# A change to a kernel

A Trainium2 kernel in raw Bass. Each change is traced through the code before it is run; then its result is given, and at the end why.

## The inputs

From the reference program:

~~~python
D_MODEL = 1024
BATCH = 1
SEQ = 512
DEPTH = 1
N_META = 16
EPS = 1e-6
ATT_HEADS = 8
ATT_HEAD_DIM = 64
ATT_WIDTH = ATT_HEADS * ATT_HEAD_DIM
Q_BLOCK = 128
HGRN_HEADS = 8
HGRN_K = 128
HGRN_V = 128
HGRN_KEY_WIDTH = HGRN_HEADS * HGRN_K
HGRN_WIDTH = HGRN_HEADS * HGRN_V
HGRN_CHUNK = 64
N_GROUPS = 4
EXPERTS_PER_GROUP = 8
N_EXPERTS = N_GROUPS * EXPERTS_PER_GROUP
TOP_K = 2
EXPERT_FF = 512
MOE_BLOCK = 128
IN_SIZES = (ATT_WIDTH, ATT_WIDTH, ATT_WIDTH, ATT_HEADS, HGRN_KEY_WIDTH, HGRN_KEY_WIDTH, HGRN_WIDTH, HGRN_WIDTH, D_MODEL, D_MODEL)
IN_WIDTH = sum(IN_SIZES)
D_FF = 2816
FOURIER_GROUPS = 8
FOURIER_GROUP_DIM = 64
D_FOURIER = FOURIER_GROUPS * FOURIER_GROUP_DIM
D_SCONV = 512
SCONV_WIDTH = 3
DN_HEADS = 4
DN_HEAD_DIM = 128
D_DN = DN_HEADS * DN_HEAD_DIM
DN_CONV_WIDTH = 3
CHUNK = 64
N_BRANCH = 3
PROJ_SIZES = (D_FOURIER, 3 * D_SCONV, 3 * D_DN, D_DN, 2 * DN_HEADS, 2 * DN_HEADS, N_BRANCH * D_MODEL)
_drawn_inputs = setup_inputs
def setup_inputs(seed=0):
    out = dict(first_inputs(seed))
    for name, value in second_inputs(seed + 1).items():
        if name != "x":
            out[name + "_2"] = value
    return out
def setup_inputs(seed=0):
    import zlib
    import numpy as np
    out = dict(_drawn_inputs(seed))
    spreads = {}
    factors = {'hgrn_norm_w': 3.416, 'b_router_group': 6.093, 'b_router_expert': 4.662, 'dn_norm_2': 3.91}
    for name, (base, spread) in spreads.items():
        noise = np.random.default_rng([zlib.crc32(name.encode()), seed]).standard_normal(out[name].shape)
        drawn = base * np.exp(spread * noise) if base else spread * noise
        out[name] = jnp.asarray(drawn.astype(out[name].dtype))
    for name, factor in factors.items():
        out[name] = (out[name] * factor).astype(out[name].dtype)
    return out
~~~

## The kernel

This version passes the check below. Parts that the changes do not touch are left out, as marked.

~~~python
from contextlib import ExitStack
import numpy as np
import concourse.bass as bass
from concourse import mybir
F32 = mybir.dt.float32
F32R = mybir.dt.float32r
I32 = mybir.dt.int32
U32 = mybir.dt.uint32
ALU = mybir.AluOpType
ACT = mybir.ActivationFunctionType
AX = mybir.AxisListType.X
MUL, ADD, SUB, MAX = ALU.mult, ALU.add, ALU.subtract, ALU.max
D, NM, S, L = 1024, 16, 512, 528
HF = 264
FF, NE, EFF = 2816, 32, 512
# ... lines 16 to 33 left out
    at, n = {}, 0
    for name, w in widths.items():
        at[name] = n
# ... lines 37 to 85 left out
    def next(self):
        self.n += 1
        return self.sem
# ... lines 89 to 91 left out
    def at(self, n):
        return self.sem, self.base + n
    def last(self):
        return self.sem, self.base + self.n
# ... lines 96 to 110 left out
    def dve(self, name):
        return self.take("dve", name)
# ... lines 113 to 125 left out
class K:
    def __init__(self, nc, a, out):
        self.nc, self.a, self.out = nc, a, out
        self.P, self.V, self.A, self.G, self.SP = nc.tensor, nc.vector, nc.scalar, nc.gpsimd, nc.sync
        self.sig = Signals(nc)
        self.ps = nc.alloc_psum_tensor("ps", [128, 8, 512], F32).ap()
# ... lines 132 to 145 left out
        self.uT, self.ul = self.both("uT", [128, 8, L])
        self.sq, self.rb = sb("sq", [128, 2, L]), sb("rb", [128, L])
        self.fin, self.eps2 = sb("fing", [128, 2, 8]), sb("eps2", [128, 1])
        self.ones, self.eps, self.warm = sb("o1", [128, 128]), sb("eps", [128, 1]), sb("warm", [128, 1])
# ... lines 150 to 153 left out
        at = -(-self.nc.sbuf_base // 32) * 32
        x = st.enter_context(self.nc.sbuf_tensor(name, shape, F32)).ap() if st else self.sb(name, shape)
        return x, self.nc.alloc_sbuf_tensor_at(name + "r", shape, F32R, offset=at).ap()
    def at(self, name, shape, offset, dt=F32):
        return self.nc.alloc_sbuf_tensor_at(name, shape, dt, offset=offset).ap()
    def high(self, st, name):
        self.uh = st.enter_context(self.nc.sbuf_tensor(name, [128, 8, L], F32R)).ap()
    def mm(self, out, lhsT, rhs, start, stop):
        return self.P.matmul(out, lhsT, rhs, start=start, stop=stop, skip_group_check=True)
# ... lines 163 to 179 left out
    def pair(self, n=3):
# ... lines 181 to 207 left out
    def chunk(self, i):
# ... lines 209 to 220 left out
def split(r0, r1):
# ... lines 222 to 263 left out
        sig = k.sig
# ... lines 265 to 312 left out
        k.A.activation(rb, rb, ACT.Exp, scale=-0.5).then_inc(self.root.next(), 1)
# ... lines 314 to 318 left out
        k.V.scalar_tensor_tensor(out=out[:, m, self.r0:L], in0=x[:, m, self.r0:L], scalar=w[m],
                                 in1=k.rb[:, 0:self.n], op0=MUL, op1=MUL).then_inc(self.scaled.next(), 1)
# ... lines 321 to 330 left out
        sig = k.sig
# ... lines 332 to 342 left out
        k.V.scalar_tensor_tensor(out=self.lo[:, m, c], in0=k.hT[:, m, c], scalar=self.gains[m],
                                 in1=self.hi[:, m, c].bitcast(F32), op0=MUL, op1=SUB).then_inc(self.parts.low.next(), 1)
# ... lines 345 to 372 left out
        k.A.activation(rb, rb, ACT.Exp, scale=-0.5).then_inc(self.root.next(), 1)
class Split:
    def __init__(self, k, name):
        self.k, self.place, self.size, self.before = k, [], [], {}
        self.cast, self.rest, self.used = k.sig.act("cast" + name), k.sig.dve("rest" + name), k.sig.pe("used" + name)
# ... lines 378 to 393 left out
    def rest_dve(self, i):
        if i < len(self.place):
            self.k.V.wait_ge(*self.cast.at(i + 1))
            high, low = self.halves(i)
# ... lines 398 to 403 left out
        self.before[i] = j
# ... lines 405 to 413 left out
        self.k, self.high, self.low = k, k.sig.act("high" + name), k.sig.dve("low" + name)
# ... lines 415 to 418 left out
        V, h = self.k.V, h.bitcast(F32)
# ... lines 420 to 454 left out
    def dve(self, read, W):
        k = self.k
        W.rest_dve(0)
        W.rest_dve(1)
        for m in range(10):
            if m < 8:
                self.n.scale_dve(k.hT, [k.vec["mix"][:, i:i + 1] for i in range(8)], k.uT, m, k.ld_h[m // 2].last())
            if m >= 2:
                self.n.low_dve(self.parts, m - 2, read.at(m - 1))
# ... lines 464 to 472 left out
        self.prob, self.probT = sb("P", [128, 3, L]), sb("PT", [128, 3, 5, 128])
        self.sm = sb("sm", [128, 3, 4])
        sig = k.sig
# ... lines 476 to 486 left out
        self.bank = {}
# ... lines 488 to 494 left out
        k, P = self.k, self.k.P
# ... lines 496 to 529 left out
        P = k.P
# ... lines 531 to 538 left out
        k, P = self.k, self.k.P
# ... lines 540 to 553 left out
        k, P = self.k, self.k.P
# ... lines 555 to 562 left out
        k, P = self.k, self.k.P
# ... lines 564 to 577 left out
        k, A = self.k, self.k.A
# ... lines 579 to 584 left out
        A.activation(f1, f1, ACT.Exp, scale=-1.0).then_inc(g.next(), 1)
        A.wait_ge(*g.last())
        A.activation(f1, f1, ACT.Ln, bias=1.0).then_inc(g.next(), 1)
# ... lines 588 to 611 left out
        k, A, i = self.k, self.k.A, p % 2
# ... lines 613 to 628 left out
        k, V = self.k, self.k.V
# ... lines 630 to 669 left out
        k, V, i = self.k, self.k.V, p % 2
# ... lines 671 to 687 left out
        sig = k.sig
        self.prod = sig.pe("bprod")
        self.sigm, self.mixed = sig.act("bsigm"), sig.dve("bmixed")
        self.part, self.chunk, self.bank = {}, {}, {}
# ... lines 692 to 695 left out
        self.chunk[m] = k.loads
        k.load(k.a["w_oa"][m, :, 1024:1536], 512, self.prod.at(m + 1))
    def pe(self, m, pair):
        k, P = self.k, self.k.P
# ... lines 700 to 719 left out
        k, A, i = self.k, self.k.A, self.part[m]
# ... lines 721 to 729 left out
    def dve(self, m):
        k, V = self.k, self.k.V
        self.W.ahead_dve(self.part[m])
        for _ in range(11):
            yield 1
        V.wait_ge(*self.sigm.at(m + 1))
        V.wait_ge(*self.prod.at(m + 1))
        if m == 0:
            V.wait_ge(*k.spilled.last())
        V.scalar_tensor_tensor(out=k.hT[:, m, NM:L], in0=self.gt[:, m % 2, :], scalar=1.0,
                               in1=k.ps[:, self.bank["prod", m], :], op0=ADD, op1=MUL).then_inc(self.mixed.next(), 1)
# ... lines 741 to 752 left out
class Hgrn:
# ... lines 754 to 764 left out
        sig = k.sig
# ... lines 766 to 779 left out
        self.bank = {}
# ... lines 781 to 786 left out
    def row(self):
# ... lines 788 to 814 left out
    def product_pe(self, n, h, r0, free):
        k, W = self.k, self.W
        wh, wl = W.halves_pe(self.part[n, h])
        self.bank[n, h] = b = self.pair()
        for t in range(8):
            for p, (w, x) in enumerate(((wh, k.uh), (wh, k.ul), (wl, k.uh))):
                for j, (c0, c1) in enumerate(split(r0, L)):
                    ins = k.mm(k.ps[:, b + j, 0:c1 - c0], w[t], x[:, t, c0:c1], t == 0 and p == 0, t == 7 and p == 2)
            if t < 7:
                yield 1
        ins.then_inc(W.used.next(), 1)
        k.give((b, b + 1), free.at(h + 1))
        yield 1
    def project_pe(self, h):
        k, P = self.k, self.k.P
# ... lines 830 to 841 left out
        k, P, i = self.k, self.k.P, h % 2
# ... lines 843 to 866 left out
    def output_pe(self, h, beat):
        k, P, i, i3 = self.k, self.k.P, h % 2, h % 3
# ... lines 869 to 887 left out
        if beat == 6:
            self.bank["sum", h] = b = self.row()
            P.wait_ge(*self.o_sq.at(h + 1))
            k.mm(k.ps[:, b, :], k.ones, k.sq[:, 0, 0:S], True, True).then_inc(self.sum.next(), 1)
            k.give((b,), self.o_log.at(h + 1))
    def act(self):
        A, lbv = self.k.A, self.lbv
# ... lines 895 to 921 left out
    def project_act(self, h):
        k, A, i, i3 = self.k, self.k.A, h % 2, h % 3
# ... lines 924 to 938 left out
        A.copy(two(self.vd), k.wide(self.bank["v", h])).then_inc(self.vd_out.next(), 1)
# ... lines 940 to 946 left out
        A.copy(self.vv[0:NM, i3, 0, :], k.ps[0:NM, b + 1, 0:128]).then_inc(self.v_out.next(), 1)
        yield 1
    def level_act(self, h, n):
        A, i = self.k.A, h % 2
# ... lines 951 to 962 left out
    def turn_act(self, h):
        k, A, i = self.k, self.k.A, h % 2
        A.wait_ge(*self.kturn.at(h + 1))
        A.copy(self.kdt[:, i, 1:5, :].rearrange("p a c -> p (a c)"), k.ps[:, 4, :])
        A.copy(self.kdt[0:NM, i, 0, :], k.ps[0:NM, 5, 0:128]).then_inc(self.kdt_out.next(), 1)
    def output_act(self, h, n):
        k, A, i = self.k, self.k.A, h % 2
# ... lines 970 to 982 left out
    def dve(self):
        k, V = self.k, self.k.V
        l0, l1 = k.vec["lb"][:, 0:8], k.vec["lb"][:, 8:16]
        m, x0, x1 = (self.lbv[:, j, :] for j in range(3))
        lb = self.lb
        V.tensor_tensor(m, l0, l1, MAX).then_inc(lb.next(), 1)
        V.wait_ge(*lb.last())
        V.tensor_tensor(x0, l0, m, SUB).then_inc(lb.next(), 1)
        V.tensor_tensor(x1, l1, m, SUB).then_inc(lb.next(), 1)
        V.wait_ge(*self.lbe.at(2))
        V.tensor_tensor(x1, x0, x1, ADD).then_inc(lb.next(), 1)
        V.wait_ge(*lb.last())
        V.reciprocal(x1, x1).then_inc(lb.next(), 1)
        V.wait_ge(*lb.last())
        V.tensor_tensor(x0, x0, x1, MUL).then_inc(lb.next(), 1)
        V.wait_ge(*lb.last())
        V.tensor_scalar(self.omv, x0, -1.0, 1.0, MUL, ADD).then_inc(lb.next(), 1)
        V.tensor_scalar(self.hn, k.vec["hn"], 0.5, None, MUL).then_inc(lb.next(), 1)
        fill = Fill()
        for h in range(10):
            fill.rest += ([self.project_dve(h)] if h < 8 else []) + [self.branch.dve(m) for m in BESIDE[h]]
            for n in range(8 if h else 0):
                if h == 9 and n in (4, 5):
                    self.ahead.rest_dve(n - 4)
                if h < 9:
                    self.level_dve(h - 1, n)
                fill(STEPS[h][0])
                if h >= 2:
                    self.output_dve(h - 2, n)
                fill(STEPS[h][1])
            fill(1000)
    def project_dve(self, h):
        k, V, W, i = self.k, self.k.V, self.W, h % 2
# ... lines 1016 to 1040 left out
    def level_dve(self, h, n):
        k, V, i = self.k, self.k.V, h % 2
        bb, kd = self.bb[:, i, :], self.kd[:, i, :]
        hs = 64 >> n
        if n < 7:
# ... lines 1046 to 1051 left out
            V.tensor_tensor(d3[:, :, 0:hs], ref, B[:, :, 0:hs], SUB).then_inc(self.d_sub.next(), 1)
            V.tensor_tensor(d3[:, :, hs:2 * hs], B[:, :, hs:2 * hs], ref, SUB).then_inc(self.d_sub.next(), 1)
        if n == 0:
            V.wait_ge(*self.E_out.at(h + 1))
            V.tensor_tensor(self.qe[:, i, :], self.q[:, i, :], self.E[:, i, NM:L], MUL).then_inc(self.qe_out.next(), 1)
            late = bb[:, NM:L].rearrange("p (c x) -> p c x", c=4)
            V.tensor_tensor(kd[:, NM:L].rearrange("p (c x) -> p c x", c=4),
                            late[:, :, 127:128].to_broadcast([128, 4, 128]), late, SUB).then_inc(self.kd_sub.next(), 1)
            V.tensor_tensor(kd[:, 0:NM], bb[:, NM - 1:NM].to_broadcast([128, NM]), bb[:, 0:NM], SUB).then_inc(
# ... lines 1061 to 1093 left out
        k, V, i, i3 = self.k, self.k.V, h % 2, h % 3
# ... lines 1095 to 1114 left out
class MixOut:
# ... lines 1116 to 1120 left out
        sig = k.sig
# ... lines 1122 to 1125 left out
        self.bank = {}
    def product_pe(self, i, xh, xl, r0, first, free):
        k = self.k
        w = self.W.halves_pe(i)
        self.bank[i] = b = k.pair()
        linear3(k, b, w, tiles(xh, 8), tiles(xl, 8), r0, r0 + S, first).then_inc(self.W.used.next(), 1)
        k.give((b, b + 1), free)
# ... lines 1133 to 1159 left out
        k, A, W = self.k, self.k.A, self.W
# ... lines 1161 to 1181 left out
    def dve(self):
        k, V, W = self.k, self.k.V, self.W
        for m in range(8):
            i = m % 2
            W.ahead_dve(2 * m)
            if m == 0:
                for x in range(8):
                    self.po.low_dve(self.oh[:, x, :], self.oH[:, x, :], self.oL[:, x, :], x)
            W.ahead_dve(2 * m + 1)
            V.wait_ge(*W.used.at(2 * m + 2))
            V.wait_ge(*self.sigm.at(m + 1))
            V.scalar_tensor_tensor(out=self.gt[:, i, :], in0=self.gt[:, i, :], scalar=1.0,
                                   in1=k.ps[:, self.bank[2 * m + 1], :], op0=ADD, op1=MUL).then_inc(
                self.gated.next(), 1)
            V.wait_ge(*self.gated.last())
            V.tensor_tensor(k.hT[:, m, NM:L], self.gt[:, i, :], k.hT[:, m, NM:L], ADD).then_inc(self.mixed.next(), 1)
        for m in range(8):
            self.pm.low_dve(k.hT[:, m, NM:L], k.uh[:, m, NM:L], k.ul[:, m, NM:L], m, W.used.at(16), scale=0.5)
        for m in range(8):
            W.ahead_dve(16 + m)
            V.wait_ge(*W.used.at(17 + m))
            if m == 0:
                V.wait_ge(*self.back.at(16))
            V.tensor_tensor(k.hT[:, m, NM:L], self.oh[:, m, :], k.ps[:, self.bank[16 + m], :], ADD).then_inc(
                self.h_out.next(), 1)
            if m >= 2:
                self.nrm.gather_dve(m - 1)
        self.nrm.gather_dve(7)
    def pool(self):
        k, G = self.k, self.k.G
        G.wait_ge(*self.po.low.at(8))
# ... lines 1213 to 1265 left out
class Route:
# ... lines 1267 to 1275 left out
        self.tokens, self.pair, self.gates = sb("rtok", [64, NOV]), sb("rpair", [128, NE // 2]), sb("rgates", [128, NBLK])
        self.row, self.rt = sb("rrow", [128, S]), sb("rroot", [128, 4])
# ... lines 1278 to 1287 left out
        sig = k.sig
# ... lines 1289 to 1297 left out
        self.rows = [sig.pdma(f"rows{i}") for i in range(4)]
        self.cleared = sig.pool("cleared")
        self.bank = {}
    def pe(self):
        k, P = self.k, self.k.P
# ... lines 1303 to 1348 left out
        A, ps, b = self.k.A, self.k.ps, self.bank["row", i]
# ... lines 1350 to 1353 left out
    def act(self):
        k, A = self.k, self.k.A
        self.norm.root_act()
        A.wait_ge(*self.tturn.at(1))
        A.copy(self.rt, k.ps[:, self.bank["lturn"] + 1, 0:4]).then_inc(self.rooted.next(), 1)
# ... lines 1359 to 1370 left out
    def pool(self):
        k, G = self.k, self.k.G
        G.dma_start(k.hT[:, :, 0:NM], k.a["m2T"]).then_inc(k.ld_m2.landing(), 16)
        for i in range(4):
            G.wait_ge(*self.rowed.at(2 * i + 2))
            G.dma_start(k.vrow[128 * i:128 * i + 128, :], self.sent[:, i, :]).then_inc(self.rows[i].landing(), 16)
        G.wait_ge(*self.rturn.at(4))
        G.memset(self.xg, 0.0).then_inc(self.cleared.next(), 1)
    def first_dve(self, out, eq, w):
        V, s, m = self.k.V, self.step, self.s[:, 3, 0:4]
# ... lines 1381 to 1385 left out
        V.tensor_tensor(out, eq, m.unsqueeze(2).to_broadcast(list(eq.shape)), ALU.is_equal).then_inc(s.next(), 1)
    def dve(self):
        k, V, mix, iota = self.k, self.k.V, self.mix, self.k.con["io"]
        for j in range(8):
            V.tensor_scalar(self.row[:, 64 * j:64 * j + 64], iota, 64.0 * j, None, ADD)
        V.tensor_scalar(self.io, iota, -1.0, 64.0, MUL, ADD).then_inc(self.step.next(), 1)
        V.wait_ge(*self.norm.root.at(1))
        for h, lgT in enumerate((self.lgT, self.lgT2)):
            V.wait_ge(*mix.logits.at(7 + h))
            p = slice(64 * h, 64 * h + 36)
            V.tensor_tensor(lgT, k.ps[p, mix.lg_bank, :], k.rb[p, 0:S], MUL).then_inc(self.lg_out.next(), 1)
        self.choose_dve()
        self.place_dve()
    def choose_dve(self):
        k, V, s = self.k, self.k.V, self.step
# ... lines 1401 to 1408 left out
        row = lambda x, n: x[:, 0:n].unsqueeze(1).to_broadcast([128, 4, n])
# ... lines 1410 to 1413 left out
        V.tensor_tensor(gd, gl, up(gm, 4), SUB).then_inc(self.gdiff.next(), 1)
        V.tensor_tensor(gx, gl, up(gm, 4), ALU.is_equal).then_inc(s.next(), 1)
# ... lines 1416 to 1429 left out
        V.tensor_tensor(e2, ee, up(v1, 32), ALU.is_equal).then_inc(s.next(), 1)
        self.first_dve(oh[:, 0], e2, row(down, 32))
        V.wait_ge(*s.last())
        V.scalar_tensor_tensor(out=ee, in0=oh[:, 0], scalar=-BIG, in1=ee, op0=MUL, op1=ADD).then_inc(s.next(), 1)
# ... lines 1434 to 1436 left out
        V.tensor_tensor(e2, ee, up(v2, 32), ALU.is_equal).then_inc(s.next(), 1)
        self.first_dve(oh[:, 1], e2, row(down, 32))
        V.tensor_tensor(v2, v2, v1, SUB).then_inc(self.vdiff.next(), 1)
# ... lines 1440 to 1455 left out
    def expert_dve(self):
        k, V, s = self.k, self.k.V, self.step
        prod = k.sq[:, 1, 0:256].rearrange("p (j e) -> p j e", j=8)
        V.tensor_tensor(prod, self.oh.rearrange("p k a e -> p (k a) e"),
                        k.con["io"][:, 0:32].unsqueeze(1).to_broadcast([128, 8, 32]), MUL).then_inc(s.next(), 1)
        V.wait_ge(*s.last())
        V.tensor_reduce(self.s[:, 7, :], prod, AX, ADD).then_inc(s.next(), 1)
    def place_dve(self):
        k, V, s = self.k, self.k.V, self.step
# ... lines 1465 to 1467 left out
        edge = self.row[:, 64:512:64]
        prod = k.sq[:, 0, 0:256].rearrange("p (k a e) -> p k a e", k=2, a=4)
# ... lines 1470 to 1476 left out
        V.tensor_tensor(prod, oh, k.ps[:, b, 0:128].rearrange("p (a e) -> p a e", a=4).unsqueeze(1).to_broadcast(
# ... lines 1478 to 1481 left out
        V.tensor_reduce(f(6), prod.rearrange("p k a e -> p (k a) e"), AX, ADD).then_inc(s.next(), 1)
        V.wait_ge(*s.last())
        V.tensor_tensor_scan(end, k.ones[:, 0:32], nob, 0.0, MUL, ADD).then_inc(s.next(), 1)
# ... lines 1485 to 1487 left out
        V.tensor_tensor(nob, end, nob, SUB).then_inc(s.next(), 1)
        V.tensor_reduce(f(9), past, AX, ADD).then_inc(s.next(), 1)
        V.wait_ge(*s.last())
        V.tensor_tensor(prod.rearrange("p k a e -> p (k a) e"), oh.rearrange("p k a e -> p (k a) e"),
                        nob.unsqueeze(1).to_broadcast([128, 8, 32]), MUL).then_inc(s.next(), 1)
        V.scalar_tensor_tensor(out=f(6), in0=f(9), scalar=-64.0, in1=f(6), op0=MUL, op1=ADD).then_inc(s.next(), 1)
        V.wait_ge(*s.last())
        V.tensor_reduce(f(8), prod.rearrange("p k a e -> p (k a) e"), AX, ADD).then_inc(s.next(), 1)
        V.tensor_tensor(self.R, iota.unsqueeze(1).to_broadcast([128, 8, 64]), f(6).unsqueeze(2).to_broadcast([128, 8, 64]),
                        ALU.is_equal)
# ... lines 1498 to 1500 left out
        V.scalar_tensor_tensor(out=f(11), in0=f(11), scalar=NE - 1.0, in1=f(7), op0=ADD, op1=SUB).then_inc(s.next(), 1)
        V.wait_ge(*s.last())
        V.scalar_tensor_tensor(out=f(10), in0=f(9), scalar=1.0, in1=f(11), op0=ALU.min, op1=MUL).then_inc(s.next(), 1)
# ... lines 1504 to 1506 left out
        V.tensor_tensor(here.rearrange("p k a n -> p (k a) n"), iota[:, 0:NBLK].unsqueeze(1).to_broadcast([128, 8, NBLK]),
                        f(10).unsqueeze(2).to_broadcast([128, 8, NBLK]), ALU.is_equal).then_inc(s.next(), 1)
# ... lines 1509 to 1516 left out
        V.tensor_scalar(self.idx, k.ps[:, b, 0:NE // 2], -1.0, float(S), MUL, ADD).then_inc(self.indexed.next(), 1)
        V.tensor_scalar(self.pair, k.ps[:, b, 0:NE // 2], -1.0, float(S), MUL, ADD).then_inc(self.given.next(), 1)
# ... lines 1519 to 1529 left out
        V.tensor_scalar(self.ov[:, 1:1 + NOV], self.ovf, NE - 1.0, None, ALU.min).then_inc(self.blocks.next(), 1)
        V.tensor_copy(self.ov[:, 0:1], end[0:1, 31:32]).then_inc(self.blocks.next(), 1)
class Experts:
    def __init__(self, k, st, route, more, free, nxt, ahead):
        self.nxt, self.ahead = nxt, ahead
        self.k, self.route, self.xg, self.idx = k, route, route.xg, route.idx
        sb = lambda name, shape, dt=F32: st.enter_context(k.nc.sbuf_tensor(name, shape, dt)).ap()
        self.more = more
        k.lend(*k.both("rmore", [128, more, SLOT], st), *free)
        self.xT, self.hT, self.ac = route.xT, route.hT, route.ac
        self.to = sb("eto", [128, 2, S], F32R)
        y, r = (x.rearrange("p a c -> p (a c)") for x in (k.uT, k.ul))
        part = lambda x, j: x[:, 1024 * j:1024 * j + 1024]
        self.yb, self.yl, self.yh = [part(y, j) for j in (0, 1)], [part(r, j) for j in (0, 1)], [part(r, j) for j in (2, 3)]
        self.chunk0 = k.loads
        sig = k.sig
        self.got = [sig.pdma(f"got{i}") for i in range(3)]
        self.xturn, self.hturn, self.into, self.outof = sig.pe("xturn"), sig.pe("hturn"), sig.pe("into"), sig.pe("outof")
# ... lines 1548 to 1554 stand in the diff
    def chunk_out(self, e):
        return self.chunk0 + (6 * e + 8 if e < NE - 1 else 6 * e + 4)
# ... lines 1557 to 1565 stand in the diff
            if e < NE:
                for c in range(4):
                    k.load(k.a["w_ein"][e, c], 2048, self.into.at(4 * e + c + 1))
            if e:
                for c in range(2):
                    k.load(k.a["w_eout"][e - 1, c], 2048, self.outof.at(2 * (e - 1) + c + 1))
        k.take_back(self.more)
    def pe(self):
        self.rows_pe(0)
# ... lines 1575 to 1599 stand in the diff
        k.mm(k.ps[:, b, :], self.yl[q % 2][:, c], self.to[:, q % 2, :], False, True).then_inc(self.comb.next(), 1)
        k.give((b,), self.added.at(n + 1))
    def rows_pe(self, e):
        k, b = self.k, self.bank("x", e)
        k.take(b)
        q, p = e // 2, slice(64 * (e % 2), 64 * (e % 2) + 64)
        k.P.wait_ge(*self.got[q % 3].at(16 * (q // 3 + 1)))
        for x in range(8):
# ... lines 1608 to 1614 stand in the diff
        for c in range(n):
            w = k.chunk(chunk + c)
            k.P.wait_ge(*k.there(chunk + c))
            for y in range(2):
                t = 2 * c + y
                for h in range(2):
# ... lines 1621 to 1628 stand in the diff
        k.take(b)
        k.P.wait_ge(*self.prod.at(e + 1))
        for x in range(4):
            ins = k.P.transpose(k.ps[:, b, 64 * x:64 * x + 64], self.ac[64:128, e % 2, 128 * x:128 * x + 128],
                                k.ident[64:128, 64:128])
        ins.then_inc(self.hturn.next(), 1)
        k.give((b,), self.h_out.at(e + 1))
    def act(self):
        k, A = self.k, self.k.A
        self.rows_act(0)
        for e in range(NE + 1):
            if e + 1 < NE:
# ... lines 1641 to 1643 left out
            if e < NE:
# ... lines 1645 to 1648 left out
                A.activation(self.ac[64:128, e % 2, :], k.ps[0:64, self.bank("in", e), :], ACT.Silu).then_inc(
                    self.silu.next(), 1)
            if e == NE:
                for i in range(3):
                    self.ahead.cast_act(i)
            if e:
                q, p = (e - 1) // 2, 64 * ((e - 1) % 2)
                A.wait_ge(*self.outof.at(2 * e))
                if q >= 2:
# ... lines 1658 to 1664 stand in the diff
    def rows_act(self, e):
        k, A = self.k, self.k.A
        A.wait_ge(*self.xturn.at(e + 1))
        if e >= 2:
            A.wait_ge(*self.into.at(4 * (e - 1)))
        A.copy(self.xT[:, e % 2].rearrange("p a c -> p (a c)"), k.ps[:, self.bank("x", e), :]).then_inc(
            self.x_out.next(), 1)
    def dve(self):
# ... lines 1673 to 1680 stand in the diff
                    V.wait_ge(*self.outof.at(2 * (e - 2)))
                V.tensor_copy(self.hT[:, (e - 1) % 2].rearrange("p a c -> p (a c)"),
                              k.ps[:, self.bank("h", e - 1), 0:256]).then_inc(self.h_out.next(), 1)
            if e < NE:
                h = self.ac[64:128, e % 2, :]
# ... lines 1686 to 1697 stand in the diff
                    self.y_dve.next(), 1)
                if p:
                    V.tensor_scalar(self.to[:, q % 2, :], self.route.row, pair[:, q:q + 1], None, ALU.is_equal).then_inc(
                        self.ones.next(), 1)
# ... lines 1702 to 1707 stand in the diff
        if n >= 8:
            k.V.wait_ge(*self.added.at(n - 7))
        k.V.tensor_tensor(h, h, k.ps[:, self.bank("to", n), :], ADD).then_inc(self.added.next(), 1)
    def first_pool(self):
        self.k.G.wait_ge(*self.route.cleared.at(1))
        self.k.G.wait_ge(*self.route.indexed.at(1))
        for q in range(3):
            self.gather_pool(q)
    def pool(self):
        k, G = self.k, self.k.G
        for q in range(3, NE // 2):
# ... lines 1719 to 1725 left out
class Overflow:
    def __init__(self, k, st, route):
        self.k, self.route, self.idx, self.ov = k, route, route.more, route.ov
# ... lines 1729 to 1731 left out
        self.hT, self.yb = sb("ovhT", [128, 4, 64]), sb("ovy", [64, D])
        self.tk, self.gt, self.to = sb("ovt", [64, 1]), sb("ovg", [64, 1]), sb("ovto", [64, S])
        sem = lambda n: Sig(k.nc.alloc_semaphore("over_" + n), 0, n)
        self.turned, self.into, self.outof = sem("turned"), sem("into"), sem("outof")
# ... lines 1736 to 1738 left out
    def run(self, count, *before):
        k, nc = self.k, self.k.nc
        with nc.If(count > 0):
# ... lines 1742 to 1744 left out
            with nc.Fori(0, NOV) as j:
                with nc.If(j < count):
                    e = k.SP.value_load(self.ov[0:1, bass.ds(j + 1, 1)], min_val=0, max_val=NE - 1)
# ... lines 1748 to 1756 left out
                    for s in (self.turned, self.into, self.outof, self.picked, self.moved, self.gated, self.summed,
# ... lines 1758 to 1775 left out
    def pe(self):
        k, P = self.k, self.k.P
# ... lines 1778 to 1794 left out
        for c in range(2):
# ... lines 1796 to 1800 left out
            ins.then_inc(self.outof.next(), 1)
        P.wait_ge(*self.summed.at(2))
        for m in range(8):
            ins = k.mm(k.ps[:, m, :], self.yb[:, 128 * m:128 * m + 128], self.to, True, True)
        ins.then_inc(self.spread.next(), 1)
    def act(self):
        k, A = self.k, self.k.A
        A.wait_ge(*self.into.at(4))
        A.activation(self.hb[:, 0, :], k.ps[0:64, 1, :], ACT.Silu).then_inc(self.silu.next(), 1)
    def dve(self, j):
        k, V = self.k, self.k.V
        V.memset(self.xg, 0.0).then_inc(self.picked.next(), 1)
        V.tensor_copy(self.ix, self.idx[:, bass.ds(j, 1)]).then_inc(self.picked.next(), 1)
        V.tensor_copy(self.tk, self.route.tokens[:, bass.ds(j, 1)]).then_inc(self.picked.next(), 1)
        V.tensor_copy(self.gt, self.route.gates[0:64, bass.ds(j + NE, 1)]).then_inc(self.picked.next(), 1)
        V.wait_ge(*self.turned.at(1))
        V.tensor_copy(self.xT.rearrange("p a c -> p (a c)"), k.ps[:, 0, :]).then_inc(self.moved.next(), 1)
        V.wait_ge(*self.silu.at(1))
        V.wait_ge(*self.picked.at(4))
        V.scalar_tensor_tensor(out=self.hb[:, 1, :], in0=self.hb[:, 0, :], scalar=self.gt, in1=k.ps[0:64, 2, :], op0=MUL,
                               op1=MUL).then_inc(self.gated.next(), 1)
        V.tensor_scalar(self.to, self.route.row[0:64], self.tk, None, ALU.is_equal).then_inc(self.moved.next(), 1)
        V.wait_ge(*self.turned.at(2))
        V.tensor_copy(self.hT.rearrange("p a c -> p (a c)"), k.ps[:, 3, 0:256]).then_inc(self.moved.next(), 1)
        V.wait_ge(*self.outof.at(2))
        for c in range(2):
            V.tensor_copy(self.yb[:, 512 * c:512 * c + 512], k.ps[0:64, 4 + c, :]).then_inc(self.summed.next(), 1)
        V.wait_ge(*self.spread.at(1))
        for m in range(8):
            h = k.hT[:, m, NM:L]
            ins = V.tensor_tensor(h, h, k.ps[:, m, :], ADD)
        ins.then_inc(self.summed.next(), 1)
class BlockEnd:
    def __init__(self, k):
        self.k, sig = k, k.sig
# ... lines 1836 to 1849 left out
        k, V, g, fin = self.k, self.k.V, self.k.vec["fin"], self.k.fin
# ... lines 1851 to 1856 left out
        k, V, x = self.k, self.k.V, self.k.hT[:, :, 0:NM]
# ... lines 1858 to 1869 left out
        k, A, rb = self.k, self.k.A, self.k.rb[:, 0:NM]
# ... lines 1871 to 1874 left out
        A.activation(rb, rb, ACT.Exp, scale=-0.5).then_inc(self.mroot.next(), 1)
    def act(self, added, W):
        k, A = self.k, self.k.A
        k.table(ACT.Ln)
        A.wait_ge(*self.small.at(6))
        A.copy(k.uh[:, :, 0:NM], self.um).then_inc(self.mhigh.next(), 1)
        for m in range(8):
            A.wait_ge(*added.at(4 * NE - 7 + m))
# ... lines 1883 to 1893 left out
    def dve(self, exp, W):
        k, V, um = self.k, self.k.V, self.um
        V.tensor_tensor(um, k.hT[:, :, 0:NM], k.vec["g"][:, 0:8].unsqueeze(2).to_broadcast([128, 8, NM]), MUL).then_inc(
            self.small.next(), 1)
        add = lambda m: exp.add_dve(4 * NE - 8 + m)
        V.wait_ge(*self.mhigh.at(1))
        V.tensor_tensor(self.lo[:, :, 0:NM], um, k.uh[:, :, 0:NM].bitcast(F32), SUB).then_inc(self.mlow.next(), 1)
        add(0)
        add(1)
        for m in range(6):
            add(m + 2)
            self.low_dve(m)
        self.low_dve(6)
        self.low_dve(7)
        W.rest_dve(3)
        for m in range(8):
            sq, w = self.squares[:, m, :], k.fin[:, 0, m:m + 1]
            V.wait_ge(*self.square.at(m + 1))
            if m:
                V.wait_ge(*self.gathered.at(m))
                V.scalar_tensor_tensor(out=self.acc, in0=sq, scalar=w, in1=self.acc, op0=MUL, op1=ADD).then_inc(
                    self.gathered.next(), 1)
            else:
                V.tensor_scalar(self.acc, sq, w, None, MUL).then_inc(self.gathered.next(), 1)
    def low_dve(self, m):
        k = self.k
        k.V.wait_ge(*self.parts.high.at(m + 1))
        k.V.scalar_tensor_tensor(out=self.lo[:, m, NM:L], in0=k.hT[:, m, NM:L], scalar=k.fin[:, 1, m:m + 1],
                                 in1=k.uh[:, m, NM:L].bitcast(F32), op0=MUL, op1=SUB).then_inc(self.parts.low.next(), 1)
# ... lines 1923 to 1931 left out
    def sum_pe(self):
# ... lines 1933 to 1935 left out
        k.mm(k.ps[:, 6, :], k.ones, self.acc, True, True).then_inc(self.sumsq.next(), 1)
# ... lines 1937 to 1943 left out
        k.A.activation(rb, rb, ACT.Exp, scale=-0.5).then_inc(self.root.next(), 1)
# ... lines 1945 to 1949 left out
    def mean_pe(self):
# ... lines 1951 to 1953 left out
        k.mm(k.ps[:, b, :], k.ones, self.squares[:, 0, :], True, True).then_inc(self.mean.next(), 1)
# ... lines 1955 to 1967 left out
def experts(k, mix, free, kept):
    W = Split(k, "f1")
    end = BlockEnd(k)
    with ExitStack() as st:
        route = Route(k, st, mix, end)
# ... lines 1973 to 1977 left out
        with ExitStack() as st2:
# ... lines 1979 to 1983 left out
            for eng in (k.P, k.V, k.A, k.G, k.SP):
                eng.wait_ge(*route.blocks.last())
# ... lines 1986 to 2002 left out
class Ffn:
# ... lines 2004 to 2028 left out
    def row(self, x):
# ... lines 2030 to 2080 left out
    def pe(self):
# ... lines 2082 to 2085 left out
        for g in range(3):
# ... lines 2087 to 2096 left out
            for m in range(8):
# ... lines 2098 to 2101 left out
                linear3(k, b, w, [self.hh[:, x, :] for x in hs], [self.hl[:, x, :] for x in hs],
                        r0, L, None if m else self.ph.low, 8 * g).then_inc(self.W.used.next(), 1)
# ... lines 2104 to 2137 left out
    def dve(self):
        k, r0, V, W, y, nxt = self.k, self.r0, self.k.V, self.W, self.k.uT, self.nxt
        rb = self.row(k.rb[:, 0:L - r0])
        for g in range(3):
            for j in range(self.NT[g]):
# ... lines 2143 to 2148 left out
                V.tensor_tensor(self.row(s), self.acc(self.bank[i]), rb, MUL).then_inc(self.rooted.next(), 1)
# ... lines 2150 to 2153 left out
                V.tensor_tensor(self.row(s), self.acc(self.bank[i + 1]), self.row(s), MUL).then_inc(self.mixed.next(), 1)
                V.wait_ge(*self.mixed.last())
                V.tensor_tensor(self.row(s), self.row(s), rb, MUL).then_inc(self.prod.next(), 1)
# ... lines 2157 to 2187 left out
    def add_dve(self, m):
        k, V, r0 = self.k, self.k.V, self.r0
        h = k.hT[:, m, r0:L]
        V.wait_ge(*self.post.scaled.at(m + 1))
        V.scalar_tensor_tensor(out=h, in0=k.uT[:, m, r0:L], scalar=0.5, in1=h, op0=MUL, op1=ADD).then_inc(
            self.added.next(), 1)
    def out_sp(self):
        k, SP = self.k, self.k.SP
        for m in range(8):
            SP.wait_ge(*self.added.at(m + 1))
# ... lines 2198 to 2223 left out
class Decays:
# ... lines 2225 to 2265 left out
    def row_dve(self, W, i):
        k, V = self.k, self.k.V
        V.wait_ge(*W.used.at(i + 1))
        V.tensor_tensor(two(self.bl), k.wide(self.bank["row"], 16), two(k.rb[0:16, :]), MUL).then_inc(self.row_out.next(), 1)
# ... lines 2270 to 2282 left out
    def pe2(self):
# ... lines 2284 to 2289 left out
        k.mm(k.ps[0:C2, b, 96:144], k.ones[0:C2, 0:C2], g, True, True).then_inc(self.cums.next(), 1)
        k.give((b, b + 1), self.el_sub.at(1))
    def dve2(self):
# ... lines 2293 to 2298 left out
        V.tensor_tensor(self.el, v8(96), self.cum, SUB).then_inc(self.el_sub.next(), 1)
# ... lines 2300 to 2308 left out
class ConvFourier:
# ... lines 2310 to 2393 left out
    def act(self):
        k, A = self.k, self.k.A
        W = self.W
        for j in range(4):
# ... lines 2398 to 2402 left out
            A.copy(two(self.uf[:, i, 0:L]), k.wide(self.bank[j, 3])).then_inc(self.f_out.next(), 1)
# ... lines 2404 to 2407 left out
            A.copy(two(self.bt[:, i]), k.wide(self.bank[j, 0])).then_inc(self.b_out.next(), 1)
            W.ahead_act(part[1])
            A.wait_ge(*W.used.at(part[1] + 1))
            A.copy(two(self.ct[:, i]), k.wide(self.bank[j, 1])).then_inc(self.c_out.next(), 1)
# ... lines 2412 to 2423 left out
        for j in range(4):
# ... lines 2425 to 2427 left out
            A.copy(self.cq[:, j % 2, :], k.ps[:, self.bank["big", j] + 1, 0:LF]).then_inc(self.q_out.next(), 1)
# ... lines 2429 to 2573 left out
    def dve(self, m):
        k, V, W, gt = self.k, self.k.V, self.W, self.gt
        mg = k.hT[:, m, NM:L]
        for what in "fs":
            for _ in range(5):
                yield 1
            W.ahead_dve(self.part[what, m])
            for _ in range(3):
                yield 1
        for _ in range(3):
            yield 1
        V.wait_ge(*self.prod.at(2 * m + 1))
        if m == 0:
            V.wait_ge(*k.spilled.last())
        V.scalar_tensor_tensor(out=mg, in0=gt[:, 0, :], scalar=1.0, in1=k.ps[:, self.bank["F", m], :], op0=ADD,
                               op1=MUL).then_inc(self.f_out.next(), 1)
        for _ in range(4):
            yield 1
        V.wait_ge(*self.prod.at(2 * m + 2))
        V.scalar_tensor_tensor(out=gt[:, 1, :], in0=gt[:, 1, :], scalar=1.0, in1=k.ps[:, self.bank["S", m], :], op0=ADD,
                               op1=MUL).then_inc(self.s_mul.next(), 1)
        V.wait_ge(*self.s_mul.last())
        V.tensor_tensor(mg, mg, gt[:, 1, :], ADD).then_inc(self.s_out.next(), 1)
        yield 1
        for _ in range(5):
            yield 1
        W.ahead_dve(self.part["d", m])
        for _ in range(3):
            yield 1
# ... lines 2603 to 2611 left out
class DeltaNet:
# ... lines 2613 to 2676 left out
    def beside(self):
# ... lines 2678 to 2690 left out
    def at(self, x, d, n):
        return x[:, d, C2 * n:C2 * n + C2]
    def row(self, b):
# ... lines 2694 to 2720 left out
    def product_pe(self, n, h, r0, free):
        k, W = self.k, self.W
        wh, wl = W.halves_pe(self.weights[n, h])
        self.bank[n, h] = b = self.beside()
        for t in range(8):
            for p, (w, x) in enumerate(((wh, k.uh), (wh, k.ul), (wl, k.uh))):
                for j, (c0, c1) in enumerate(split(r0, L)):
                    ins = k.mm(k.ps[:, b + j, 0:c1 - c0], w[t], x[:, t, c0:c1], t == 0 and p == 0, t == 7 and p == 2)
            if t < 7:
                yield 1
        ins.then_inc(W.used.next(), 1)
        k.give((b, b + 1), free)
        yield 1
# ... lines 2734 to 2940 left out
    def project_act(self, h):
        k, A, W = self.k, self.k.A, self.W
        late = 4 if h else 0
# ... lines 2944 to 3050 left out
    def dve(self):
        V = self.k.V
        V.memset(self.xb, 0.0).then_inc(self.zero.next(), 1)
        fill = Fill()
        fill.rest.append(self.project_dve(0))
        fill(1000)
        for h in range(4):
            fill.rest += self.stream(h, self.z_dve, self.gates_dve, self.project_dve)
            self.prepare_dve(h, fill)
            self.decay_dve(h, fill)
            for m in range(1, 7):
                self.invert_dve(h, m, fill)
            for d in range(2):
                V.tensor_tensor(self.k.sq[:, d, :], self.source("q", h), self.EG[:, d, :], MUL).then_inc(
                    self.qd_out.next(), 1)
                fill(2)
            for step in range(NC2):
                for d in range(2):
                    self.step_dve(h, step, d, fill)
            self.finish_dve(h, fill)
            fill(1000)
# ... lines 3072 to 3088 left out
    def project_dve(self, h):
        W = self.W
        late = 5 if h else 0
# ... lines 3092 to 3229 left out
class MixerEnd:
# ... lines 3231 to 3346 left out
    def add_dve(self, m):
        k, V = self.k, self.k.V
        V.wait_ge(*self.post.scaled.at(m + 1))
        if m == 0:
            V.wait_ge(*self.h_back.at(16))
        h = k.hT[:, m, NM:L]
        V.tensor_tensor(h, h, self.gb[:, m, NM:L], ADD).then_inc(self.added.next(), 1)
def mixer(k, norm, nxt, kept):
    with ExitStack() as st:
# ... lines 3356 to 3381 left out
        free = [s.last() for s in net.sigs + [gates.sent, k.spilled]]
# ... lines 3383 to 3464 left out
def program(nc, a, out):
# ... lines 3466 to 3468 left out
    mix, free = block1(k)
    with ExitStack() as k.st:
        norm, W, free = experts(k, mix, free, kept)
# ... lines 3472 to 3477 left out
        last, free = mixer(k, mixed, second, kept)
# ... lines 3479 to 3493 left out
~~~

## The check

Each version is built for the chip and then run in the instruction-level simulator with its race detector on. The run must end, and the outputs must be finite and agree with the reference within bounds. A version can fail by a data race, a semaphore race, a deadlock, NaN or inf, wrong values, a read of memory that it has not written, or a refusal by the build. The simulator fills memory that was never written with NaN and refuses most reads of bytes that still belong to an earlier tile.

## Change 1, to the kernel above

~~~diff
--- before.py
+++ after.py
@@ -1548,7 +1548,7 @@
         self.comb = sig.pe("ecomb")
         self.x_out, self.silu, self.y_act, self.high = sig.act("exout"), sig.act("silu"), sig.act("ey"), sig.act("eyhigh")
         self.prod, self.h_out, self.y_dve, self.low = sig.dve("eprod"), sig.dve("ehout"), sig.dve("ey"), sig.dve("eylow")
-        self.ones, self.added = sig.dve("eones"), sig.dve("eadded")
+        self.ones, self.added, self.split = sig.dve("eones"), sig.dve("eadded"), sig.dve("esplit")
         self.sigs = [self.added, self.outof, self.silu]
     def chunk_in(self, e):
         return self.chunk0 + (6 * e - 2 if e else 0)
@@ -1557,9 +1557,17 @@
     def bank(self, what, e):
         if what == "to" and e >= 4 * NE - 8:
             return 6 + e % 2
-        return {"x": (0, 0), "in": (2, 3), "h": (4, 4), "out": (6, 7), "to": (1, 5)}[what][e % 2]
+        if what == "to":
+            return (1, 3, 5, 7)[e % 4]
+        if what == "in" and e == 1:
+            return 3
+        return {"x": 0, "in": 2, "h": 4, "out": 6}[what]
     def steps(self, e):
         return range(4 * (e - 3), 4 * (e - 3) + 4) if e >= 3 else ()
+    def early(self, e):
+        return self.steps(e) if e < NE else self.steps(e)[:2]
+    def late(self, e):
+        return () if e < NE else self.steps(e)[2:]
     def sp(self):
         k = self.k
         for e in range(NE + 1):
@@ -1575,25 +1583,24 @@
         for e in range(NE + 1):
             if e < NE:
                 self.product_pe("in", e, self.xT[:, e % 2], self.chunk_in(e), 4, self.x_out.at(e + 1), self.into,
-                                self.steps(e), self.prod.at(e + 1))
+                                self.prod.at(e + 1))
                 if e == 0:
                     self.nxt.meta_pe()
-            else:
-                for n in self.steps(e)[0:3]:
-                    self.to_pe(n)
             if e + 1 < NE:
                 self.rows_pe(e + 1)
             if e:
                 self.turn_pe(e - 1)
-                for n in self.steps(e)[3:]:
+                for n in self.early(e):
                     self.to_pe(n)
                 self.product_pe("out", e - 1, self.hT[:, (e - 1) % 2], self.chunk_out(e - 1), 2, self.h_out.at(e),
-                                self.outof, (), self.y_act.at(e), self.y_dve.at(e))
+                                self.outof, self.y_act.at(e), self.y_dve.at(e))
+                for n in self.late(e):
+                    self.to_pe(n)
     def to_pe(self, n):
         k, b, (q, m) = self.k, self.bank("to", n), divmod(n, 8)
         k.take(b)
         if m == 0:
-            k.P.wait_ge(*self.low.at(q + 1))
+            k.P.wait_ge(*self.low.at(q + 2 if q == NE // 2 - 1 else q + 1))
             k.P.wait_ge(*self.ones.at(q + 1))
         c = slice(128 * m, 128 * m + 128)
         k.mm(k.ps[:, b, :], self.yh[q % 2][:, c], self.to[:, q % 2, :], True, False)
@@ -1608,7 +1615,7 @@
             ins = k.P.transpose(k.ps[:, b, 64 * x:64 * x + 64], self.xg[p, q % 3, 128 * x:128 * x + 128], k.ident[p, p])
         ins.then_inc(self.xturn.next(), 1)
         k.give((b,), self.x_out.at(e + 1))
-    def product_pe(self, what, e, x, chunk, n, ready, used, beside, *free):
+    def product_pe(self, what, e, x, chunk, n, ready, used, *free):
         k, b = self.k, self.bank(what, e)
         k.take(b)
         k.P.wait_ge(*ready)
@@ -1621,8 +1628,6 @@
                     o = 1024 * y + 512 * h
                     ins = k.mm(k.ps[64 * h:64 * h + 64, b, :], x[:, t, :], w[:, o:o + 512], t == 0, t == 2 * n - 1)
             ins.then_inc(used.next(), 1)
-            if beside and c:
-                self.to_pe(beside[c - 1])
         k.give((b,), *free)
     def turn_pe(self, e):
         k, b = self.k, self.bank("h", e)
@@ -1658,7 +1663,10 @@
                     A.wait_ge(*self.comb.at(8 * (q - 1)))
                 A.copy(self.yb[q % 2][p:p + 64, 0:512], k.ps[0:64, self.bank("out", e - 1), :]).then_inc(
                     self.y_act.next(), 1)
-                if p:
+                if e > NE - 2:
+                    A.wait_ge(*self.y_act.at(e))
+                    A.copy(self.yh[q % 2][p:p + 64, 0:512], self.yb[q % 2][p:p + 64, 0:512]).then_inc(self.high.next(), 1)
+                elif p:
                     A.wait_ge(*self.y_dve.at(e))
                     A.wait_ge(*self.y_act.at(e))
                     A.copy(self.yh[q % 2], self.yb[q % 2]).then_inc(self.high.next(), 1)
@@ -1673,8 +1681,6 @@
         k, V = self.k, self.k.V
         gates, pair = self.route.gates, self.route.pair
         for e in range(NE + 1):
-            for n in self.steps(e)[0:3]:
-                self.add_dve(n)
             if e:
                 V.wait_ge(*self.hturn.at(e))
                 if e >= 3:
@@ -1686,12 +1692,14 @@
                 V.wait_ge(*self.silu.at(e + 1))
                 V.scalar_tensor_tensor(out=h, in0=h, scalar=gates[64:128, e:e + 1], in1=k.ps[64:128, self.bank("in", e), :],
                                        op0=MUL, op1=MUL).then_inc(self.prod.next(), 1)
-            for n in self.steps(e)[3:]:
+            for n in self.early(e):
                 self.add_dve(n)
             if e == NE:
                 for i in range(3):
                     self.ahead.rest_dve(i)
-            if e:
+            if e > NE - 2:
+                self.last_dve(e)
+            elif e:
                 q, p = (e - 1) // 2, 64 * ((e - 1) % 2)
                 V.wait_ge(*self.outof.at(2 * e))
                 V.tensor_copy(self.yb[q % 2][p:p + 64, 512:1024], k.ps[64:128, self.bank("out", e - 1), :]).then_inc(
@@ -1702,6 +1710,29 @@
                     V.wait_ge(*self.high.at(q + 1))
                     V.tensor_tensor(self.yl[q % 2], self.yb[q % 2], self.yh[q % 2].bitcast(F32), SUB).then_inc(
                         self.low.next(), 1)
+    def last_dve(self, e):
+        k, V = self.k, self.k.V
+        q, p = (e - 1) // 2, 64 * ((e - 1) % 2)
+        rows = slice(p, p + 64)
+        y, yh, yl = (x[q % 2][rows] for x in (self.yb, self.yh, self.yl))
+        V.wait_ge(*self.outof.at(2 * e))
+        if p:
+            V.tensor_copy(yh[:, 512:1024], k.ps[64:128, self.bank("out", e - 1), :]).then_inc(self.split.next(), 1)
+            V.wait_ge(*self.split.last())
+            V.tensor_tensor(yl[:, 512:1024], k.ps[64:128, self.bank("out", e - 1), :], yh[:, 512:1024].bitcast(F32),
+                            SUB).then_inc(self.y_dve.next(), 1)
+        else:
+            V.tensor_scalar(self.to[:, q % 2, :], self.route.row, self.route.pair[:, q:q + 1], None, ALU.is_equal).then_inc(
+                self.ones.next(), 1)
+            V.tensor_copy(y[:, 512:1024], k.ps[64:128, self.bank("out", e - 1), :]).then_inc(self.y_dve.next(), 1)
+            V.wait_ge(*self.y_dve.at(e))
+            V.tensor_copy(yh[:, 512:1024], y[:, 512:1024]).then_inc(self.split.next(), 1)
+            V.wait_ge(*self.split.last())
+            V.tensor_tensor(yl[:, 512:1024], y[:, 512:1024], yh[:, 512:1024].bitcast(F32), SUB).then_inc(self.split.next(), 1)
+        V.wait_ge(*self.high.at(e - NE // 2 + 1))
+        V.tensor_tensor(yl[:, 0:512], y[:, 0:512], yh[:, 0:512].bitcast(F32), SUB).then_inc(self.low.next(), 1)
+        for n in self.late(e):
+            self.add_dve(n)
     def add_dve(self, n):
         k, h = self.k, self.k.hT[:, n % 8, NM:L]
         k.V.wait_ge(*self.comb.at(n + 1))
~~~

### Trace

1. The hunks, in order.
   - `split = sig.dve("esplit")` is a new DVE signal.
   - `bank`: x is always 0, in is 2 (3 for e=1), h is 4, out is 6, and to is `(1,3,5,7)[n%4]`. For n>=120, to stays `6+n%2`. `early`/`late` split `steps(32)` into two halves.
   - PE: all `to_pe` calls now sit after `turn_pe`, and the late ones after product "out".
   - `to_pe`: q=15 waits for low 17.
   - `product_pe` drops `beside`.
   - ACT: for e=31 and e=32, only half `yh[p:p+64, 0:512]` is copied.
   - DVE: adds move after prod, and `last_dve` handles e=31 and e=32.

2. Step numbering, with NE=32. `steps(3)`=0..3, `steps(17)`=56..59, `steps(31)`=112..115, `steps(32)`=116..119. BlockEnd's `add(m)` covers 120..127. On e=32 PE issues 116,117, then out of expert 31, then 118,119. DVE adds 116,117 before `last_dve` and 118,119 at its end. Every n is added once and in ascending order, so `added.at(n+1)` stays meaningful.

3. Do the single banks deadlock PE at the start?
   - e=0: in 0 takes bank 2, and rows 1 takes bank 0 after x_out 1, which in 0 already waited for.
   - e=1: in 1 takes bank 3, as the old table did, so whatever `meta_pe` does with banks at that point meets the same claim. Rows 2, turn 0 (bank 4) and out 0 (bank 6) follow.
   - e=2: in 2 takes bank 2 behind prod 1. Turn 1 takes bank 4 behind h_out 1. Out 1 takes bank 6 behind y_act 1 and y_dve 1, both produced at DVE/ACT e=1.
   - e=3: in 3 needs prod 3. DVE issues it at e=2, after hturn 2 (PE e=2, turn 1) and silu 3 (ACT e=2), and before its own wait for outof 4. No cycle.

4. Do the moved adds form a cycle? At e=3, PE runs 0..3 in banks 1,3,5,7, four distinct banks. Bank 3 was given by in 1 with prod 2. They need low 1 and ones 1 from DVE e=2. DVE e=3 does h_out 3, prod 4, then adds 0..3, then waits for outof 6. PE issues 0..3 before out 2, so both sides move. PE e=4 needs prod 4, which DVE issued before the adds. n=4 takes bank 1 behind added 1. For e=17 the same holds: n=56 takes bank 1 behind added 53, from DVE e=16.

5. ACT's wait `comb.at(8 * (q - 1))`: for e=31, q=15, it asks for 112, n=111, which PE issues at e=30. For e=17, q=8, it asks for 56, n=55, PE e=16. Both come earlier than the out that ACT is reading.

6. PSUM conflicts on shared banks. Bank 2 is read by ACT on 0:64 and by DVE on 64:128, which are different quadrants. It is given back with `prod`, and DVE waited for silu first, so prod covers ACT's read. Bank 6 is read the same way and given back by both y_act and y_dve. In `last_dve` with p=64, bank 6 is read twice. y_dve 32 sits on the second read, so n=120 cannot take bank 6 too early. With p=0 the only PSUM read carries y_dve 31. n=121 takes bank 7 behind added 120.

7. Counts at the tail.
   - high: e=2,4,..,30 give 15, then e=31 gives 16 and e=32 gives 17. DVE waits for `e - 16 + 1` = 16 and 17. Matches.
   - low: 15 from e=30, then 16 and 17. PE at n=112 (q=14) waits for 15, and at n=120 for q+2=17. Matches.
   - ones: 15, then 16 at e=31. n=120 waits for 16.
   - y_dve: one per e, 31 and 32. In `last_dve` the p=0 branch waits for `y_dve.at(31)`, just issued.
   - y_act: ACT waits for `y_act.at(e)` before its half copy.

8. Are all bytes of yh[1], yl[1] for q=15 written? Columns 0:512 of yh come from ACT for rows 0:64 and 64:128. Columns 512:1024 come from DVE for both. yl gets both column halves in both calls. The right half of yb rows 64:128 is not refreshed through `yb` at e=32, and no printed line reads it as `yb` after that. The ACT copy of the full `yb`, which would have, is now on the `elif` branch.

9. Same-engine reads after writes on DVE, which need a wait by the Trainium skill's VectorE page. yh right half is written with split, and `split.last()` is awaited before the subtraction. The copy of y into yh waits for y_dve. The final subtraction reads ACT's bytes behind high. PE reads the right half of yl (split 2, y_dve 32) behind low 17, a later instruction on the same DVE queue. The passing code relies on this form too, where the un-incremented `self.row` writes precede a signalled one. The rule that settles it is that ScalarE/VectorE queues are strict FIFO with a pipeline drain between ops. Cross-engine visibility through a later DVE increment therefore follows.

10. Overwrite hazards on index 1. Its last users are n=104..111. ACT waits for comb 112. DVE has added 112..115 (comb 116) before `last_dve(31)` writes `to[:,1]`, yh and yl, although `ones` moved one expert earlier. For q=14, index 0 is used by n=112..119 and is not touched.

11. Operand legality. At e=31 `y` and `yh` both start at partition 0. At e=32 the first subtraction takes one PSUM and one SBUF input, both at 64, and the last takes two SBUF inputs at 64. No mismatched quadrant arises, and only one tensor comes from PSUM. Outputs are F32R in SBUF. DVE already writes F32R at `yl` and `to`, but the high half was ACT's cast before. If DVE's copy rounded differently, the low part would absorb the difference only after rounding. The subtraction reads the stored bits, so the sum remains y.

12. `product_pe` callers: "in" passes ready, used=into, free=prod. "out" passes used=outof and two frees. No stale `()` remains. Chunk order in(e), out(e-1) is unchanged, so SP's `load` waits still match. How `Signals` places "esplit" and how BlockEnd's PE part takes banks are left out.

13. The tail on three engines. ACT e=32 casts ahead, waits for outof 64 and comb 112, and gives y_act 32 and high 17. DVE e=32 waits for outof 64 and high 17, then gives low 17 and adds 118,119. PE needs added 115 and 116 for banks 5 and 7, both from DVE e=31. Nothing waits backwards.

14. Weighing: no fault follows from the printed lines. The riskiest new access is PE's read of yh[1] and yl[1] at n=120, closed by `self.low.at(q + 2 ...)`=17 behind high 17. The remaining doubt is in the omitted signal allocator and BlockEnd bank handling. The forecast is a pass.

Verdict before the run: it passes the check (chance of passing: 83 in 100).

### Result

The version passed the check. It also gave the right result on a Trainium2 chip.

## Why change 1 passed

A near version failed with a data race:

~~~text
RaceCondition: Single-core race (core 0)
READ(uT) without proper synchronization with prior op WRITE(uT) which is Activation instruction #532, but this READ is only synchronized with Activation instructions through #531.
Prior Instruction I-9716 : ACT TensorCopy wait:S[pe_ecomb74]>=112 out=[dt.float32@uT_set+1024:[[4224, 64], [1, 512]]] in=[dt.float32@ps_set+3072:[[4096, 64], [1, 512]]]  update:S[act_ey77]++1
Current Instruction I-10338 : DVE TensorTensor wait:S[act_eyhigh78]>=15 out=[dt.float32r@uTr_50_set+1024:[[4224, 64], [1, 512]]] in=[dt.float32@uT_set+1024:[[4224, 64], [1, 512]], dt.float32@uTr_50_set+3072:[[4224, 64], [1, 512]]] op=AluOpType.subtract  update:S[dve_eylow82]++1
~~~

From that version to this one:

~~~diff
--- before.py
+++ after.py
@@ -1730,5 +1730,5 @@
             V.wait_ge(*self.split.last())
             V.tensor_tensor(yl[:, 512:1024], y[:, 512:1024], yh[:, 512:1024].bitcast(F32), SUB).then_inc(self.split.next(), 1)
-        V.wait_ge(*self.high.at(e - NE // 2))
+        V.wait_ge(*self.high.at(e - NE // 2 + 1))
         V.tensor_tensor(yl[:, 0:512], y[:, 0:512], yh[:, 0:512].bitcast(F32), SUB).then_inc(self.low.next(), 1)
         for n in self.late(e):
~~~

The change alters what one `high` increment means. Experts up to e=30 give one per pair: e=2,4,..,30, 15 in all. For e=31 and e=32 ACT copies half a row block each time, giving 16 and 17. `last_dve` then reads `y[:, 0:512]` and `yh[:, 0:512]`, both written by ACT, so its wait must count in the new units. `V.wait_ge(*self.high.at(e - NE // 2 + 1))` asks for 16 and 17. The ACT chain carries the rest: the copy of PSUM into `yb`, then `A.wait_ge(*self.y_act.at(e))`, then the `high` copy.

The near version asked for `e - NE // 2`, which is 15 at e=31. The message shows `act_eyhigh78]>=15` on the DVE subtraction, already met by e=30. Its input at `uT_set+1024`, 64 partitions by 512, is what ACT's I-9716 writes after `pe_ecomb74]>=112`: `yb[1]`, left columns, first 64 rows. Nothing else orders the two. Likely the read of `yh` raced as well, and at e=32 a wait for 16 would miss 17; the message names neither.

The deciding rule, from the code and the message: the wait must name a count that the producing copy, or an instruction ordered behind it, reaches, since engines are ordered only through semaphores.

The trace in hindsight. Step 7 decided it: it recounts `high` as 15, 16, 17 and matches both waits; the near version's message confirms that count. One step whose drain ground does not carry, 9: "FIFO with a pipeline drain between ops. Cross-engine visibility through a later DVE increment therefore follows". The Trainium skill's VectorE page calls the drain not a data-visibility fence. The printed waits also give it: at e=32 `split.last()` is 3, covering e=31's write of `yl` (split 2), and bank 6 is given with `y_dve.at(32)`, likely waited for in `k.take(b)`, whose body is left out. Step 12 named the left-out signal allocator and bank handling; the pass shows no failure from them here, in the simulator and on the chip.

To carry over. When a change makes the last trips raise a semaphore per half instead of per pair, recount its value at each of those trips and compare it with every wait on it, on every consuming engine.
